# A change to a kernel

A Trainium2 kernel in Tile. Each change is traced through the code before it is run; then its result is given, and at the end why.

## The inputs

From the reference program:

~~~python
D_MODEL = 1024
BATCH = 1
SEQ = 512
DEPTH = 2
MLSTM_HEADS = 4
MLSTM_DH = 64
MLSTM_CHUNK = 64
CONV_K = 4
HGRN_HEADS = 4
HGRN_DK = 64
HGRN_DV = 64
HGRN_CHUNK = 32
SWA_Q_HEADS = 8
SWA_KV_HEADS = 2
SWA_DH = 64
WINDOW = 128
ROPE_THETA = 500000.0
ROT_DIM = SWA_DH // 4
D_FF = 4 * D_MODEL
PLE_DIM = 256
EPS = 1e-6
MLSTM_W = MLSTM_HEADS * MLSTM_DH
HGRN_KW = HGRN_HEADS * HGRN_DK
HGRN_VW = HGRN_HEADS * HGRN_DV
SWA_QW = SWA_Q_HEADS * SWA_DH
SWA_KVW = SWA_KV_HEADS * SWA_DH
MIX_W = MLSTM_W + HGRN_VW + SWA_QW
IN_SPLITS = (MLSTM_W, MLSTM_W, MLSTM_W, MLSTM_W, MLSTM_HEADS, MLSTM_HEADS,
             HGRN_KW, HGRN_KW, HGRN_VW, HGRN_VW, SWA_QW, SWA_KVW, SWA_KVW)
IN_W = 4 * MLSTM_W + 2 * MLSTM_HEADS + 2 * HGRN_KW + 2 * HGRN_VW + SWA_QW + 2 * SWA_KVW
HEAD_DIM = 64
MIX_WIDTH = D_MODEL
A_HEADS = 4
DIFF_QK_DIM = HEAD_DIM // 2
DIFF_V_DIM = HEAD_DIM
B_HEADS = 6
C_HEADS = 6
DILATED_PATTERNS = ((128, 1), (512, 4), (2048, 16))
Q_BLOCK = 128
D_FF_2 = 2816
def setup_inputs(seed=0):
    out = dict(first_inputs(seed))
    for name, value in second_inputs(seed + 1).items():
        if name != "x":
            out[name + "_2"] = value
    return out
def setup_inputs(seed=0):
    import zlib
    import numpy as np
    out = dict(_drawn_inputs(seed))
    spreads = {}
    factors = {'mlstm_conv_b': 6.907,
     'mlstm_norm_g': 3.499,
     'hgrn_lb_logits': 8.0,
     'hgrn_norm_g': 3.157,
     'swa_q_norm_g': 8.0,
     'swa_k_norm_g': 8.0,
     'swa_sinks': 5.84,
     'ple_norm_g': 7.245,
     'ple_post_norm_g': 2.716,
     'b_mod_2': 4.057,
     'g_attn_2': 8.0,
     'diff_lambda_2': 8.0,
     'subln_g_2': 36.64,
     'forget_bias_2': 30.765,
     'g_mlp_2': 8.0,
     'conv_b_2': 8.0,
     'g_final_2': 8.308}
    for name, (base, spread) in spreads.items():
        noise = np.random.default_rng([zlib.crc32(name.encode()), seed]).standard_normal(out[name].shape)
        drawn = base * np.exp(spread * noise) if base else spread * noise
        out[name] = jnp.asarray(drawn.astype(out[name].dtype))
    for name, factor in factors.items():
        out[name] = (out[name] * factor).astype(out[name].dtype)
    return out
~~~

## The kernel

This version passes the check below. Parts that the changes do not touch are left out, as marked.

~~~python
import math
from contextlib import ExitStack, contextmanager, nullcontext
import numpy as np
import concourse.bass as bass
import concourse.tile as tile
from concourse import mybir
F32 = mybir.dt.float32
F32R = mybir.dt.float32r
I32 = mybir.dt.int32
AF = mybir.ActivationFunctionType
ALU = mybir.AluOpType
AX = mybir.AxisListType
PSUM = bass.MemoryType.PSUM
DRAM = bass.MemoryType.DRAM
P = 128
S = 512
NT = S // P
D = 1024
NF = D // P
DEPTH = 2
EPS = 1e-6
SUB_EPS = 1e-5
PAUSES = {
# ... lines 24 to 27 left out
LAZY = (1,)
HALF_UP = (0,)
BIG = -1.0e30
SYNC = mybir.DependencyInfo(mybir.DependencyClass.Sync, mybir.DependencyReason.DATA)
HSLOT = 1024
FULL = (slice(0, S),)
HALVES = (slice(0, S // 2), slice(S // 2, S))
N_TOK1 = (256, 256, 256, 264, 256, 256, 256)
O_SWA, O_MV, O_HI, O_MO, O_HG = 0, 768, 1032, 1288, 1544
NB1 = sum(N_TOK1)
ROW1G = 256 + 256 + 64 + 64 + 8
SWA_ORDER = (0, 4, 1, 5, 2, 6, 3, 7)
# ... lines 40 to 44 left out
def _rows(ap, shape):
    return ap.broadcast_to(shape)
class Builder:
    def __init__(self, ctx, tc, d, out, cfg=None):
# ... lines 49 to 51 left out
        pool = lambda n, **k: ctx.enter_context(tc.tile_pool(name=n, bufs=1, **k))
        self.cp, self.gp, self.wp, self.sp = pool("cp"), pool("gp"), pool("wp"), pool("sp")
# ... lines 54 to 57 left out
        self.pend, self.nstart, self.sread, self.done = [], 0, None, {}
        xa = cp.tile([P, NF * S], F32, name="x")
# ... lines 60 to 66 left out
        self.ident = cp.tile([P, P], F32, name="ident")
        nc.gpsimd.dma_start(self.ident, d["c_ident"])
        self.ones = cp.tile([P, P], F32, name="ones")
        nc.vector.memset(self.ones, 1.0)
        self.R1 = cp.tile([P, S], F32, name="R1")
        self.rt1 = cp.tile([P, NT], F32, name="rt1")
        self.mod = [cp.tile([P, 48], F32, name=f"mod{l}") for l in range(DEPTH)]
        self.v1 = [self.load_vec(cp, "vec1", l, [P, 32], f"vec1_{l}", eng=nc.scalar) for l in range(DEPTH)]
    def pool(self, name):
        return self.tc.tile_pool(name=name, bufs=1, reuse_waits="tile")
    def slot(self, which, dt=F32):
        return self.gp.tile([P, S], dt, name="slot" + which, tag=which, bufs=16)
    @contextmanager
    def wide(self):
        old, self.banks = self.banks, ("mm", "S", "T")
        yield
        self.banks = old
    def mm(self):
        self.nmm += 1
        return self.ps(self.banks[self.nmm % len(self.banks)])
    def tmp(self):
        return self.sp.tile([P, S], F32, name="tmp", tag="tmp", bufs=4)
    def ps(self, tag, shape=(P, S), name=None):
        bufs = {'mm': 3, 'S': 2, 'T': 2, 'o': 1}[tag]
        return self.pp.tile(list(shape), F32, name=name or "ps_" + tag, tag="ps_" + tag, bufs=bufs)
    def rsqrt(self, pool, out, src, scale, eps, n, name, gp=False):
        nc = self.nc
        v = pool.tile([P, n], F32, name=name + "_v", tag="rs_v%d" % n, bufs=2)
        t = pool.tile([P, n], F32, name=name + "_t", tag="rs_t%d" % n, bufs=2)
# ... lines 96 to 107 left out
    def split(self, hi, lo, src, eng=None):
        nc = self.nc
        nc.scalar.copy(hi, src)
        nc.vector.tensor_tensor(lo, src, hi.bitcast(F32), ALU.subtract)
    def wload(self, name, idx, n, tiles=None, parts=2, ahead=True):
        nc, wp = self.nc, self.wp
        hs, step = [], n // parts
        if tiles:
            mt = [tiles() for _ in range(-(-n // S))]
        with self.tc.high_priority() if ahead else nullcontext():
            for j in range(parts):
                raw = wp.tile([P, HSLOT], F32, name="wr", tag="wr", bufs=3)[:, :step]
                nc.sync.dma_start(raw, self.d[name][idx][:, j * step:(j + 1) * step])
                if not tiles:
                    hi = wp.tile([P, HSLOT], F32R, name="wh", tag="wh", bufs=4)[:, :step]
                    lo = wp.tile([P, HSLOT], F32R, name="wl", tag="wl", bufs=4)[:, :step]
                    self.split(hi, lo, raw)
                    hs.append((hi, lo))
                    continue
                o = j * step
                while o < (j + 1) * step:
                    c = min(S - o % S, (j + 1) * step - o)
                    u = slice(o % S, o % S + c)
                    self.split(*(t[:, u] for t in mt[o // S]), raw[:, o - j * step:o - j * step + c])
                    o += c
        if not tiles:
            return lambda o, c: tuple(t[:, o % step:o % step + c] for t in hs[o // step])
        return lambda o, c: tuple(t[:, o % S:o % S + c] for t in mt[o // S])
    def mtile(self, pool):
        return (pool.tile([P, S], F32R, name="m_h", tag="m_h", bufs=self.nm),
                pool.tile([P, S], F32R, name="m_l", tag="m_l", bufs=self.nm))
    def mm3(self, out, prs):
        nc = self.nc
        n = len(prs)
        for i, (ah, al, bh, bl) in enumerate(prs):
            nc.tensor.matmul(out, ah, bh, start=i == 0, stop=False)
            nc.tensor.matmul(out, ah, bl, start=False, stop=False)
            m = nc.tensor.matmul(out, al, bh, start=False, stop=i == n - 1)
        return m.ins
    def feat_group(self, w, kt, ng, act, sink, m0=0, parts=FULL):
        for sl in parts:
            for m in range(ng):
                pt = self.mm()[:, :sl.stop - sl.start]
                self.mm3(pt, [w((m * kt + k) * P, P) + (act[k][0][:, sl], act[k][1][:, sl]) for k in range(kt)])
                self.tick(3 * kt * (sl.stop - sl.start))
                self.emit(sink, m0 + m, pt, sl)
    def tok_group(self, w, kt, c, act, sink, ts=range(NT)):
        for t in ts:
            pt = self.mm()[:, :c]
            tt = slice(t * P, t * P + P)
            self.done[t] = self.mm3(pt, [(act[k][0][:, tt], act[k][1][:, tt]) + w(k * c, c) for k in range(kt)])
            self.tick(3 * kt * c)
            self.emit(sink, t, pt)
    @contextmanager
    def held(self, left):
        self.late = []
        with self.wide():
            yield
        self.flush(left)
        late, self.late = self.late, None
        for sink, args in late:
            sink(*args)
    def emit(self, sink, *args):
        if self.late is None:
            sink(*args)
        else:
            self.late.append((sink, args))
    def start(self, steps):
        self.flush(1)
        next(steps)
        pause = PAUSES.get(self.nstart, (9000, 15000))
        self.nstart += 1
        self.pend.append([steps, 0.0, pause[0], pause[1]])
    def tick(self, work):
        if self.pend:
            self.pend[0][1] += work
            if self.pend[0][1] >= self.pend[0][2]:
                self.step()
    def step(self):
        self.pend[0][1:3] = 0.0, self.pend[0][3]
        try:
            next(self.pend[0][0])
        except StopIteration:
            self.pend.pop(0)
    def flush(self, left=0):
        while len(self.pend) > left:
            self.step()
    def norm_stats(self, xs, sl, R, rt, gp=True):
        nc = self.nc
        half = lambda tag, bufs: self.sp.tile([P, S // 2], F32, name=tag, tag=tag, bufs=bufs)
# ... lines 198 to 211 left out
        dg = self.sp.tile([P, S // 2 + 32], F32, name="n_dg", tag="n_dg", bufs=1)[:, 0:S // 2]
# ... lines 213 to 218 left out
    def load_vec(self, pool, name, idx, shape, tag, bufs=1, dt=F32, bc=None, eng=None):
        t = pool.tile(shape, dt, name=tag, tag=tag, bufs=bufs)
        src = self.d[name] if idx is None else self.d[name][idx]
        if bc:
            src = src.partition_broadcast(bc)
        (eng or self.nc.gpsimd).dma_start(t, src)
        return t
    def hsplit(self, act, g, sl):
        nc = self.nc
        for i in range(NF):
            h, l = act[i][0][:, sl], act[i][1][:, sl]
            nc.scalar.activation(h, self.x[i][:, sl], AF.Copy, scale=g[:, i:i + 1])
            nc.vector.scalar_tensor_tensor(l, self.x[i][:, sl], g[:, i:i + 1], h.bitcast(F32), ALU.mult, ALU.subtract)
    def pairs(self, sets):
        return [(self.slot(w, F32R), self.slot(w, F32R)) for w in sets]
    def pre_scaled(self, g, sets, R, rt, lazy=False):
        st = {}
        def half(sl):
            if not st:
                st["act"] = self.pairs(sets)
            self.hsplit(st["act"], g, sl)
            if lazy:
                yield
            yield from self.norm_stats(self.x, sl, R, rt)
        half.st = st
        return half
    def pre_normed(self, g, shift, sets):
        st, nc = {}, self.nc
        def half(sl):
            if not st:
                st["act"] = self.pairs(sets)
            yield from self.norm_stats(self.x, sl, self.R1, self.rt1)
            for i in range(NF):
                h, l = st["act"][i][0][:, sl], st["act"][i][1][:, sl]
                t = self.tmp()[:, sl]
                nc.vector.scalar_tensor_tensor(t, self.x[i][:, sl], g[:, i:i + 1], self.R1[:, sl], ALU.mult, ALU.mult)
                nc.scalar.activation(h, t, AF.Identity, bias=shift[:, i:i + 1])
                nc.vector.scalar_tensor_tensor(l, t, shift[:, i:i + 1], h.bitcast(F32), ALU.add, ALU.subtract)
        half.st = st
        return half
    def block1_consts(self, pool):
        nc, d = self.nc, self.d
        self.c_swam = self.load_vec(pool, "c_swam", None, [P, 256], "c_swam")
        self.c_lvl = self.load_vec(pool, "c_lvl", None, [P, 7 * 64], "c_lvl", dt=I32)
    def rope1(self, pool):
        nc = self.nc
        pos = pool.tile([P, NT], I32, name="pos")
        nc.gpsimd.dma_start(pos, self.d["posT"])
        inv = pool.tile([P, 8], F32, name="inv")
        nc.gpsimd.dma_start(inv, self.d["c_inv"].partition_broadcast(P))
        pf = pool.tile([P, NT], F32, name="pf")
        nc.vector.tensor_copy(pf, pos)
        ang = pool.tile([P, NT, 8], F32, name="ang")
# ... lines 272 to 274 left out
        k = pool.tile([P, NT * 8], F32, name="rk")
        r = pool.tile([P, NT * 8], F32, name="rr")
# ... lines 277 to 288 left out
        rc = pool.tile([P, NT * 8], F32, name="rc")
        gt = pool.tile([P, NT * 8], F32, name="rg")
# ... lines 291 to 295 left out
        self.cc = pool.tile([P, NT, 16], F32, name="cc")
        self.ss = pool.tile([P, NT, 16], F32, name="ss")
# ... lines 298 to 303 left out
    def pre_in1(self, l):
        X, _ = self.sets if l == 0 else self.sets[::-1]
        return self.pre_scaled(self.v1[l][:, 0:8], (X,) * NF, self.R1, self.rt1)
    def block1_layer(self, l, nxt):
# ... lines 308 to 313 left out
        _, Y = self.sets
# ... lines 315 to 322 left out
    def mixers1(self, l, mp, act, nxt):
        nc = self.nc
        X, Y = self.sets
# ... lines 326 to 329 left out
        def bias(off, n):
            t = mp.tile([P, 264], F32, name="brow", tag="brow", bufs=2)[:, :n]
            nc.gpsimd.dma_start(t, self.d["row1"][l, off:off + n].partition_broadcast(P))
            return t
        def tok_sink(off, n, dst):
            b = bias(off, n)
            return lambda t, pt: nc.vector.scalar_tensor_tensor(dst(t), pt, rt[:, t:t + 1], b, ALU.mult, ALU.add)
        yf = {}
        def feat_sink(base):
            def sink(m, pt, sl):
                j = base + m
                if j < 4:
                    t = self.slot(Y)
                    y = t
                else:
                    t = mp.tile([P, S + 4], F32, name=f"yf{j}")
                    y = t[:, 4:S + 4]
                nc.vector.tensor_tensor(y, pt, R, ALU.mult)
                nc.scalar.activation(y, y, AF.Identity, bias=fv[:, j:j + 1])
                yf[j] = t
            return sink
        def feat(g):
            self.feat_group(self.wload("w_f1", l * 4 + g, 8 * 256), 8, 2, act, feat_sink(2 * g))
        ysw = [mp.tile([P, 768], F32, name=f"ysw{t}") for t in range(NT)]
# ... lines 354 to 367 left out
        yhi = [mp.tile([P, 256], F32, name=f"yhi{t}") for t in range(NT)]
# ... lines 369 to 372 left out
        gm = [mp.tile([P, 256], F32, name=f"gm{t}") for t in range(NT)]
        gg = [mp.tile([P, 256], F32, name=f"gg{t}") for t in range(NT)]
        yv = [mp.tile([P, 4, 66], F32, name=f"yv{t}") for t in range(NT)]
        yg = [mp.tile([P, 8], F32, name=f"yg{t}") for t in range(NT)]
        w = self.wload("w_mv1", l, 8 * 264, parts=4)
        bmv = bias(O_MV, 264)
        def mv_sink(t, pt):
            h3 = lambda ap: ap.rearrange("p (h e) -> p h e", e=64)
            nc.vector.scalar_tensor_tensor(yv[t][:, :, 0:64], h3(pt[:, 0:256]), rt[:, t:t + 1], h3(bmv[:, 0:256]),
                                           ALU.mult, ALU.add)
            nc.gpsimd.memset(yv[t][:, :, 64:66], 1.0)
            nc.vector.scalar_tensor_tensor(yg[t], pt[:, 256:264], rt[:, t:t + 1], bmv[:, 256:264], ALU.mult, ALU.add)
# ... lines 385 to 404 left out
            def gate_sink(t, pt, b=b, dst=dst, silu=silu):
                z = dst[t]
                nc.vector.scalar_tensor_tensor(z, pt, rt[:, t:t + 1], b, ALU.mult, ALU.add)
                th = self.tmp()[:, 0:256]
                nc.scalar.activation(th, z, AF.Tanh, scale=0.5)
                if silu:
                    nc.vector.scalar_tensor_tensor(th, th, 1.0, z, ALU.add, ALU.mult)
                    nc.vector.tensor_tensor(z, th, gh[:, 256:512], ALU.mult)
                else:
                    nc.vector.scalar_tensor_tensor(z, th, 1.0, gh[:, 0:256], ALU.add, ALU.mult)
# ... lines 415 to 417 left out
        sub = lambda y, i: [y[t][:, i * P:i * P + P] for t in range(NT)]
        sink = lambda m, pt, sl: nc.vector.tensor_tensor(self.x[m][:, sl], self.x[m][:, sl], pt, ALU.add)
# ... lines 420 to 428 left out
        for sl in HALVES:
            self.feat_group(wo, 2, 8, act, sink, 0, (sl,))
            self.start(nxt(sl))
    def to_feat(self, which, src, tag="T"):
        nc = self.nc
        pt = self.ps(tag)
        for t in range(NT):
            nc.tensor.transpose(pt[:, t * P:t * P + P], src[t], self.ident)
        h, lo = self.slot(which, F32R), self.slot(which, F32R)
        self.split(h, lo, pt)
        return h, lo
    def swa(self, l, mp, sp, ysw, row):
# ... lines 441 to 443 left out
        gqk = sp.tile([P, 64], F32, name="gqk")
        nc.vector.tensor_tensor(gqk, gq, gk, ALU.mult)
        nc.vector.tensor_copy(gqk[:, 0:16], gk[:, 0:16])
        ssq = sp.tile([P, NT * 10], F32, name="sw_ssq")
# ... lines 448 to 453 left out
        rr = sp.tile([P, NT * 10], F32, name="sw_r")
        self.rsqrt(sp, rr, ssq, 1.0 / 64, EPS, NT * 10, "sw")
        rq8 = sp.tile([P, NT * 10], F32, name="sw_r8")
        nc.vector.tensor_scalar(rq8, rr, 0.125, None, ALU.mult)
        nq8 = sp.tile([P, NT * 10], F32, name="sw_n8")
        nc.vector.tensor_scalar(nq8, rr, -0.125, None, ALU.mult)
        nsk = sp.tile([P, 8], F32, name="sw_nsk")
        nc.vector.tensor_scalar(nsk, sinks, -1.0, None, ALU.mult)
        for t in range(NT):
# ... lines 463 to 469 left out
            a = sp.tile([P, 10, 16], F32, name="sw_a", tag="sw_a", bufs=1)
            b = sp.tile([P, 10, 16], F32, name="sw_b", tag="sw_b", bufs=1)
# ... lines 472 to 477 left out
        for f in range(5):
# ... lines 479 to 481 left out
            h = self.slot(self.sets[1]) if f < 2 else sp.tile([P, S], F32, name=f"sw_q{f}")
            nc.scalar.copy(h, pt)
            qs.append(h)
        for t in range(NT):
# ... lines 486 to 489 left out
            mx = sp.tile([P, 8], F32, name="sw_mx", tag="sw_mx", bufs=2)
            es = sp.tile([P, 8], F32, name="sw_es", tag="sw_es", bufs=2)
            den = sp.tile([P, 8], F32, name="sw_den", tag="sw_den", bufs=2)
            r8, n8 = rq8[:, t * 10:t * 10 + 8], nq8[:, t * 10:t * 10 + 8]
            po = self.ps("o")
            for j in range(8):
# ... lines 496 to 498 left out
                s = sp.tile([P, 256], F32, name="sw_s", tag="sw_s", bufs=3)[:, :w]
# ... lines 500 to 507 left out
                if j % 2 == 1:
                    pT = sp.tile([P, S], F32, name="sw_pT", tag="sw_pT", bufs=2)
# ... lines 510 to 522 left out
    def hgrn(self, l, mp, yf, yhi):
        nc = self.nc
        X, Y = self.sets
        sp = mp
        if l > 0:
            lg = self.load_vec(sp, "lb1", None, [P, 4], "lb1")
            lt = sp.tile([P, 16], F32, name="lb_t")
# ... lines 530 to 543 left out
        one = sp.tile([P, 1], F32, name="hg_one")
        nc.vector.memset(one, 1.0)
        q_, k_, G_, qG, kt_, eE = [], [], [], [], [], []
        for i in range(2):
# ... lines 548 to 552 left out
            G = self.slot(Y)
# ... lines 554 to 571 left out
            ee = sp.tile([P, NT], F32, name=f"hg_ee{i}")
# ... lines 573 to 584 left out
            kt = sp.tile([P, 3 * P], F32, name=f"hg_kt{i}")
            nc.scalar.copy(kt, pt[:, 0:3 * P])
            q_.append(q); k_.append(k); G_.append(G); qG.append(qg); kt_.append(kt); eE.append(ee)
        st = [[None] + [sp.tile([P, P], F32, name=f"hg_st{i}{c}") for c in range(3)] for i in range(2)]
# ... lines 589 to 602 left out
        A = [self.slot(Y) for h in range(4)]
# ... lines 604 to 610 left out
        for lev in range(8):
# ... lines 612 to 635 left out
            for i in range(2):
                kk, qq = ops[i]
                for c in range(NT):
                    o, u = i * 256 + c * 64, c * P
                    for r in (0, 64) if lev else (0,):
                        for hh, b in enumerate((0, 64)):
# ... lines 642 to 644 left out
                            if self.sread is not None:
                                self.tc.add_manual_dep(m.ins, self.sread.name, SYNC, reason="both banks")
# ... lines 647 to 665 left out
        for c in range(NT):
            cs = slice(c * P, c * P + P)
            po = self.ps("o")
            for i in range(2):
                if c > 0:
                    nc.tensor.matmul(po[:, i * P:i * P + P], qG[i][:, (c - 1) * P:c * P], st[i][c], start=True, stop=False)
                for hh in range(2):
                    h = 2 * i + hh
                    nc.tensor.matmul(po[:, h * 64:h * 64 + 64], A[h][:, cs], yhi[c][:, h * 64:h * 64 + 64],
                                     start=c == 0, stop=hh == 1 or c == 0)
            nc.scalar.copy(oS[c // 2][:, (c % 2) * 256:(c % 2) * 256 + 256], po[:, 0:256])
        ssq = sp.tile([P, 16], F32, name="hg_ssq")
        for u in range(2):
# ... lines 679 to 681 left out
        r = sp.tile([P, 16], F32, name="hg_r")
        self.rsqrt(sp, r, ssq, 1.0 / 64, EPS, 16, "hg")
        self.hgo = oS, r
    def hgrn_out(self, gg):
        oS, r = self.hgo
        for u in range(2):
            o3 = oS[u].rearrange("p (a e) -> p a e", e=64)
            self.nc.vector.tensor_tensor(o3, o3, r[:, u * 8:u * 8 + 8].unsqueeze(2).broadcast_to([P, 8, 64]), ALU.mult)
        for t in range(NT):
            o = (t % 2) * 256
            self.nc.vector.tensor_tensor(gg[t], oS[t // 2][:, o:o + 256], gg[t], ALU.mult)
    def mlstm(self, l, mp, sp, yf, yv, yg, fv, fb):
        nc = self.nc
        X, Y = self.sets
        pi, pf = self.ps("T"), self.ps("T")
        for t in range(NT):
            tt = slice(t * P, t * P + P)
            nc.tensor.transpose(pi[0:4, tt], yg[t][:, 0:4], self.ident)
            nc.tensor.transpose(pf[0:4, tt], yg[t][:, 4:8], self.ident)
        one = sp.tile([4, 1], F32, name="ml_one")
        nc.vector.memset(one, 1.0)
        f, e = [sp.tile([P, S], F32, name="ml_W", tag="ml_W", bufs=2)[0:4, :] for _ in range(2)]
        a, M = [sp.tile([P, S], F32, name=n, tag=n, bufs=1)[0:4, :] for n in ("ml_P0", "ml_Md")]
# ... lines 705 to 716 left out
        md = self.dp.tile([1, 4 * S], F32, name=f"ml_md{l}")
        nc.gpsimd.dma_start(md.rearrange("o (h s) -> (o h) s", h=4), M)
        pc = self.ps("T")
        for t in range(NT):
            tt = slice(t * P, t * P + P)
            nc.tensor.transpose(pc[:, t * 4:t * 4 + 4], a[:, tt], self.ident[0:4, 0:4])
            nc.tensor.transpose(pc[:, 16 + t * 4:20 + t * 4], nm[:, tt], self.ident[0:4, 0:4])
        ac = sp.tile([P, 32], F32, name="ml_ac")
        nc.vector.tensor_copy(ac, pc[:, 0:32])
        guard = sp.tile([P, 16], F32, name="ml_gd")
        nc.scalar.activation(guard, ac[:, 16:32], AF.Exp)
        cw, cb = fv[:, 8:24], fv[:, 24:28]
        cw2 = sp.tile([P, 16], F32, name="ml_cw")
        cb2 = sp.tile([P, 4], F32, name="ml_cb")
# ... lines 731 to 735 left out
        for i in (0, 2, 1, 3):
            y = yf[4 + i]
            nc.vector.memset(y[:, 0:4], 0.0)
            z = sp.tile([P, S], F32, name="ml_W", tag="ml_W", bufs=2)
# ... lines 740 to 743 left out
            th = sp.tile([P, S], F32, name="ml_W", tag="ml_W", bufs=2)
# ... lines 745 to 749 left out
        nS = sp.tile([P, NT, 4, 66], F32, name="ml_nS")
        self.mlo = nS, guard
        yield
        for h in range(4):
# ... lines 754 to 758 left out
            Md = sp.tile([P, NT, P], F32, name="ml_Md", tag="ml_Md", bufs=1)
            nc.gpsimd.affine_select(Md, Mb.rearrange("p (c t) -> p c t", t=P), [[0, NT], [1, P]], ALU.is_ge, 1.0e30,
                                    base=0, channel_multiplier=-1)
            for j in range(NT):
                w = S - j * P
                js = slice(j * P, j * P + P)
                pt = self.ps("ST"[j % 2])[:, :w]
                self.done["head", h] = nc.tensor.matmul(pt, k[b:b + 64, js], q[b:b + 64, j * P:S], start=True, stop=True).ins
                W = sp.tile([P, S], F32, name="ml_W", tag="ml_W", bufs=2)[:, :w]
                aj = ac[:, j * 4 + h:j * 4 + h + 1]
# ... lines 769 to 771 left out
                Pj = sp.tile([P, w], F32, name=f"ml_P{j}", tag=f"ml_P{j}", bufs=1)
                nc.vector.tensor_tensor(Pj, pt, W, ALU.mult)
                Ps.append(Pj)
            po = self.ps("T")
            for t in range(NT):
                for j in range(t + 1):
                    nc.tensor.matmul(po[:, t * 66:t * 66 + 66], Ps[j][:, (t - j) * P:(t - j) * P + P], yv[j][:, h, :],
                                     start=j == 0, stop=j == t)
            nc.scalar.copy(nS[:, :, h, :], po[:, 0:264].rearrange("p (t e) -> p t e", e=66))
            yield
    def mlstm_out(self, mp, sp, gm):
# ... lines 783 to 785 left out
        r = sp.tile([P, 16], F32, name="ml_r")
# ... lines 787 to 789 left out
        ssq = sp.tile([P, 16], F32, name="ml_ssq")
# ... lines 791 to 796 left out
        rs = sp.tile([P, 16], F32, name="ml_rs")
# ... lines 798 to 804 left out
    def mlp1(self, l, fp, act, nxt):
        nc, d = self.nc, self.d
        X, Y = self.sets
# ... lines 808 to 810 left out
        def up(c):
            out = []
            def sink(m, pt, sl):
                r = self.tmp()[:, sl]
                nc.scalar.activation(r, pt, AF.Relu)
                nc.vector.tensor_tensor(r, r, r, ALU.mult)
                if c == 7:
                    nc.vector.tensor_tensor(r, r, R2[:, sl], ALU.mult)
                if not sl.start:
                    out.append(self.mtile(fp))
                h, lo = out[m]
                self.split(h[:, sl], lo[:, sl], r)
            ld = lambda g: self.wload("w_up1", l * 16 + c * 2 + g, 8 * 256)
            if c or l not in HALF_UP:
                for g in range(2):
                    self.feat_group(ld(g), 8, 2, act, sink, 2 * g)
            else:
                ws = [ld(g) for g in range(2)]
                for left, sl in zip((1, 0), HALVES):
                    for g in range(2):
                        self.feat_group(ws[g], 8, 2, act, sink, 2 * g, (sl,))
            acts[c] = out
        yt = lambda: fp.tile([P, S], F32, name="yacc", tag="yacc", bufs=NF)
        yacc = [yt() for m in range(NF)]
        R2 = self.R1
        R = fp.tile([P, S], F32, name="g_R")
        rt = fp.tile([P, NT], F32, name="g_rt")
        pre = self.pre_scaled(vec[:, 16:24], (X,) * NF, R, rt)
        def down(c):
            def sink(m, pt, sl):
                if c == 7:
                    nc.vector.tensor_tensor(self.x[m][:, sl], self.x[m][:, sl], pt, ALU.add)
# ... lines 843 to 849 left out
                if c == 6:
                    nc.vector.tensor_tensor(yacc[m], yacc[m], R2, ALU.mult)
                    nc.vector.tensor_tensor(self.x[m], self.x[m], yacc[m], ALU.add)
            ws = [self.wload("w_dn1", l * 16 + c * 2 + g, 4 * 512) for g in range(2)]
            for sl in HALVES if c == 7 else FULL:
                for g in range(2):
                    self.feat_group(ws[g], 4, 4, acts[c], sink, 4 * g, (sl,))
                if c == 7:
                    self.start(pre(sl))
# ... lines 859 to 866 left out
        for k in range(2):
            raw = self.tmp()
            nc.gpsimd.dma_start(raw, d["pT"][l][:, k * S:k * S + S])
            h, lo = self.mtile(fp)
            self.split(h, lo, raw)
# ... lines 872 to 879 left out
        def enorm(sl):
            yield from self.norm_stats(ee, sl, Re, rt)
            for m in range(NF):
                nc.vector.scalar_tensor_tensor(ee[m][:, sl], ee[m][:, sl], gh[:, m:m + 1], Re[:, sl], ALU.mult, ALU.mult)
        def gsink(m, pt, sl):
            z = self.tmp()[:, sl]
            nc.vector.tensor_tensor(z, pt, R[:, sl], ALU.mult)
            nc.scalar.activation(z, z, AF.Tanh, scale=0.5)
            nc.vector.scalar_tensor_tensor(ee[m][:, sl], z, 1.0, ee[m][:, sl], ALU.add, ALU.mult)
            nc.vector.tensor_tensor(self.x[m][:, sl], self.x[m][:, sl], ee[m][:, sl], ALU.add)
        w = self.wload("w_pp1", l, 2 * 1024)
        for sl in HALVES:
            self.feat_group(w, 2, 8, pe, lambda m, pt, sl: nc.scalar.copy(ee[m][:, sl], pt), 0, (sl,))
            self.start(enorm(sl))
        ws = [self.wload("w_pg1", l * 4 + g, 8 * 256, (lambda: self.mtile(fp)) if g >= 2 else None) for g in range(4)]
        for sl in HALVES:
            if not sl.start:
                with self.held(1):
                    for g in range(2):
                        self.feat_group(ws[g], 8, 2, act, gsink, 2 * g, (sl,))
            for g in range(0 if sl.start else 2, 4):
                self.feat_group(ws[g], 8, 2, act, gsink, 2 * g, (sl,))
            if nxt:
                self.flush()
                self.start(nxt(sl))
    def mod_done(self, l, pool):
        nc, mod = self.nc, self.mod[l]
        vec = self.load_vec(pool, "vec2", l, [P, 64], "vec2")
        nc.vector.tensor_tensor(mod, mod, vec[:, 16:64], ALU.add)
        nc.vector.scalar_tensor_tensor(mod[:, 8:16], mod[:, 8:16], 1.0, vec[:, 0:8], ALU.add, ALU.mult)
        nc.vector.scalar_tensor_tensor(mod[:, 32:40], mod[:, 32:40], 1.0, vec[:, 8:16], ALU.add, ALU.mult)
        nc.vector.tensor_scalar(mod[:, 40:48], mod[:, 40:48], 0.5, None, ALU.mult)
    def silu_c(self, pool, after):
        nc = self.nc
        self.sc = pool.tile([P, D], F32, name="sc")
        nc.scalar.copy(self.sc[:, 0:1], after[:, 0:1])
        nc.gpsimd.dma_start(self.sc, self.d["c_row"].partition_broadcast(P))
        th = pool.tile([P, D], F32, name="sc_th", tag="wm", bufs=2)
        nc.scalar.activation(th, self.sc, AF.Tanh, scale=0.5)
        nc.vector.scalar_tensor_tensor(self.sc, th, 1.0, self.sc, ALU.add, ALU.mult)
        nc.vector.tensor_scalar(self.sc, self.sc, 0.5, None, ALU.mult)
    def mod_part(self, l, pool, j0, j1):
        nc = self.nc
        for j in range(j0, j1):
            w = pool.tile([P, D], F32, name="wm", tag="wm", bufs=2)
            nc.sync.dma_start(w, self.d["w_mod"][l][:, j * D:j * D + D])
            nc.vector.tensor_tensor_reduce(w, w, self.sc, 1.0, 0.0, ALU.mult, ALU.add, accum_out=self.mod[l][:, j:j + 1])
    def block2_consts(self, pool):
        nc = self.nc
        lv = lambda n, w: self.load_vec(pool, n, None, [P, w], n)
        self.c_caus = lv("c_caus", S)
        self.c_dil = lv("c_dil", S)
        self.ra = lv("c_ropea", NT * 64)
        self.rb = lv("c_ropeb", NT * 128)
    def pre_in2(self, l):
        return self.pre_normed(self.mod[l][:, 8:16], self.mod[l][:, 0:8], ("A",) * NF)
    def block2_layer(self, l, pre, nxt):
        mid = self.pre_normed(self.mod[l][:, 32:40], self.mod[l][:, 24:32], ("A",) * 6 + ("B",) * 2)
        with self.pool(f"b2m{l}") as mp:
            self.mixers2(l, mp, pre.st["act"], mid)
        if self.cfg.get("stop") == ("mix2", l):
            return
        with self.pool(f"b2f{l}") as fp, self.wide():
            self.mlp2(l, fp, mid.st["act"], nxt)
    def rope_group(self, mp, pt, t, tab, half, nh):
        nc = self.nc
        w = nh * 2 * half
        a = mp.tile([P, 256], F32, name="rp_a", tag="rp_a", bufs=6)[:, :w]
        b = mp.tile([P, 256], F32, name="rp_b", tag="rp_b", bufs=2)[:, :w]
# ... lines 949 to 957 left out
    def rope_proj(self, mp, w, act, tab, half, dst):
        nc = self.nc
        a = {}
        def sink(t, pt):
            a[t] = self.rope_group(mp, pt, t, tab, half, 128 // half)
        self.tok_group(w, 8, 256, act, sink)
        for f in range(2):
            tp = self.ps("mm")
            for t in range(NT):
                nc.tensor.transpose(tp[:, t * P:t * P + P], a[t][:, f * P:f * P + P], self.ident)
            nc.scalar.copy(dst[f], tp)
    def score_pair(self, qk, ws):
        nc = self.nc
        pts = [self.ps("S")[:, :ws] for _ in range(2)]
        for u, (q, k, row) in enumerate(qk):
            i = nc.tensor.matmul(pts[u], q, k, start=True, stop=True, tile_position=None if row is None else (row, 0))
            if not u and self.sread is not None:
                self.tc.add_manual_dep(i.ins, self.sread.name, SYNC, reason="pair")
        return pts
    def softmax_pair(self, mp, qk, t, in1s, scale):
# ... lines 978 to 981 left out
        for pt, in1 in zip(pts, in1s):
            s = mp.tile([P, S], F32, name="at_s", tag="at_s", bufs=5)[:, :w]
            st = mp.tile([P, 2], F32, name="at_st", tag="at_st", bufs=8)
            i = nc.vector.tensor_tensor_reduce(s, pt, in1, -scale, 3.0e38, ALU.add, ALU.min, accum_out=st[:, 0:1])
            self.sread = i.ins
            nc.scalar.activation(s, s, AF.Exp, bias=st[:, 0:1], scale=-1.0, accum_out=st[:, 1:2])
            out.append((s, st[:, 1:2]))
        return out
    def pv(self, mp, s, t, po, v):
        nc = self.nc
        w = (t + 1) * P
        tp = self.ps("T")
        for c in range(t + 1):
            nc.tensor.transpose(tp[:, c * P:c * P + P], s[:, c * P:c * P + P], self.ident)
        pT = mp.tile([P, S], F32, name="at_pT", tag="at_pT", bufs=3)[:, :w]
        nc.scalar.copy(pT, tp[:, :w])
        for c in range(t + 1):
            nc.tensor.matmul(po, pT[:, c * P:c * P + P], v(c), start=c == 0, stop=c == t)
    def pv2(self, mp, ss, t, po, v):
        nc = self.nc
        w = (t + 1) * P
        pTs = []
        for s in ss:
            tp = self.ps("T")
            for c in range(t + 1):
                nc.tensor.transpose(tp[:, c * P:c * P + P], s[:, c * P:c * P + P], self.ident)
            pT = mp.tile([P, S], F32, name="at_pT", tag="at_pT", bufs=3)[:, :w]
            nc.scalar.copy(pT, tp[:, :w])
            pTs.append(pT)
        for c in range(t + 1):
            for u, pT in enumerate(pTs):
                nc.tensor.matmul(po[u * 64:u * 64 + 64], v(c, u), pT[:, c * P:c * P + P], start=c == 0, stop=c == t,
                                 tile_position=(0, u * 64))
    def out_scaled(self, dst, po, rden, n):
        nc = self.nc
        pr = self.ps("T")
        rb = self.tmp()[:, 0:n * P]
        nc.vector.tensor_copy(rb.rearrange("p (h e) -> p h e", e=64), rden.unsqueeze(2).broadcast_to([P, 2 * n, 64]))
        for i in range(n):
            nc.tensor.transpose(pr[:, i * P:i * P + P], rb[:, i * P:i * P + P], self.ident)
        nc.scalar.copy(rb, pr[:, 0:n * P])
        nc.vector.tensor_tensor(dst, po[:, 0:n * P], rb, ALU.mult)
    def parts_of(self, which, ys, i):
        h, lo = self.slot(which, F32R), self.slot(which, F32R)
        for t in range(NT):
            tt = slice(t * P, t * P + P)
            self.split(h[:, tt], lo[:, tt], ys[t][:, i * P:i * P + P])
        return h, lo
    def mixers2(self, l, mp, act, nxt):
        nc = self.nc
        X, Y = "A", "B"
# ... lines 1033 to 1038 left out
        qk = [self.slot(Y) for m in range(6)]
        ws = [self.wload("w_c2", l * 3 + g, 8 * 256, bpair if g == 2 else None, ahead=g < 2) for g in range(3)]
        qk_sink = lambda m, pt, sl: nc.scalar.copy(qk[m][:, sl], pt)
        for left, sl in zip((1, 0), HALVES):
            self.flush(left)
            for g in range(3):
                self.feat_group(ws[g], 8, 2, act, qk_sink, 2 * g, (sl,))
        yc = [mp.tile([P, 390], F32, name=f"yc{t}") for t in range(NT)]
        w = self.wload("w_cv2", l, 8 * 390, parts=4)
        self.tok_group(w, 8, 390, act, lambda t, pt: nc.scalar.copy(yc[t], pt))
        pf = self.ps("o")
        for t in range(NT):
            nc.tensor.transpose(pf[0:6, t * P:t * P + P], yc[t][:, 384:390], self.ident)
        f = mp.tile([6, S], F32, name="fg_f")
        e = mp.tile([6, S], F32, name="fg_e")
        one = mp.tile([6, 1], F32, name="fg_one")
# ... lines 1055 to 1062 left out
        fd = self.dp.tile([1, 6 * S], F32, name=f"fg_d{l}")
        nc.gpsimd.dma_start(fd.rearrange("o (h s) -> (o h) s", h=6), f)
        qka = [self.slot(Y) for m in range(4)]
        for g in range(2):
            w = self.wload("w_a2", l * 2 + g, 8 * 256)
            self.rope_proj(mp, w, act, self.ra, 16, qka[2 * g:2 * g + 2])
        for t in reversed(range(NT)):
            po = self.ps("o")
            den = mp.tile([P, 6], F32, name="at_den", tag="at_den", bufs=2)
            for i in range(3):
                pair, ss = [], []
                for h in (2 * i, 2 * i + 1):
                    fbt = mp.tile([P, S], F32, name="fg_b", tag="fg_b", bufs=3)
# ... lines 1076 to 1078 left out
                    pair.append(fbt[:, :w])
                with self.tc.issue_after(self.done[1]) if t == NT - 1 else nullcontext():
                    both = self.softmax_pair(mp, [(qk[i][b:b + 64], qk[3 + i][b:b + 64], None) for b in (0, 64)], t, pair, 0.125)
                for u, (s, dn) in enumerate(both):
                    nc.vector.reciprocal(den[:, 2 * i + u:2 * i + u + 1], dn)
                    ss.append(s)
                self.pv2(mp, ss, t, po[:, i * P:i * P + P], lambda c, u: yc[c][:, (2 * i + u) * 64:(2 * i + u) * 64 + 64])
            self.out_scaled(yc[t][:, 0:384], po, den, 3)
        ya = [mp.tile([P, 256], F32, name=f"ya{t}") for t in range(NT)]
        w = self.wload("w_av2", l, 8 * 256)
        self.tok_group(w, 8, 256, act, lambda t, pt: nc.scalar.copy(ya[t], pt))
        lam = mp.tile([P, 4], F32, name="lam")
        junk = mp.tile([P, 32], F32, name="lam_j")
# ... lines 1092 to 1098 left out
        for t in reversed(range(NT)):
            po = self.ps("o")
            den = mp.tile([P, 4], F32, name="df_den", tag="df_den", bufs=2)
            msk = self.c_caus[:, (3 - t) * P:]
            for h in range(4):
# ... lines 1104 to 1108 left out
                c = mp.tile([P, 1], F32, name="df_c", tag="df_c", bufs=4)
                nc.vector.reciprocal(c, d1)
                nc.vector.scalar_tensor_tensor(c, c, d0, lam[:, 2:3], ALU.mult, ALU.mult)
                nc.vector.scalar_tensor_tensor(s0, s1, c, s0, ALU.mult, ALU.add)
                self.pv(mp, s0, t, po[:, h * 64:h * 64 + 64], lambda c: ya[c][:, h * 64:h * 64 + 64])
            o3 = ya[t].rearrange("p (h e) -> p h e", e=64)
            nc.vector.tensor_tensor(o3, po[:, 0:256].rearrange("p (h e) -> p h e", e=64),
                                    den.unsqueeze(2).broadcast_to([P, 4, 64]), ALU.mult)
            sq = self.tmp()[:, 0:256].rearrange("p (h e) -> p h e", e=64)
            nc.scalar.activation(sq, o3, AF.Square)
            ssq = mp.tile([P, 4], F32, name="df_ssq", tag="df_ssq", bufs=2)
            nc.vector.tensor_reduce(ssq, sq, AX.X, ALU.add)
            r = mp.tile([P, 4], F32, name="df_r", tag="df_r", bufs=2)
            self.rsqrt(mp, r, ssq, 1.0 / 64, SUB_EPS, 4, "df")
            for h in range(4):
                a = ya[t][:, h * 64:h * 64 + 64]
                nc.vector.scalar_tensor_tensor(a, a, r[:, h:h + 1], gs, ALU.mult, ALU.mult)
        qkb = [self.slot(Y) for m in range(6)]
        for g in range(3):
            w = self.wload("w_b2", l * 3 + g, 8 * 256)
            self.rope_proj(mp, w, act, self.rb, 32, qkb[2 * g:2 * g + 2])
        yb = [mp.tile([P, 384], F32, name=f"yb{t}") for t in range(NT)]
        w = self.wload("w_bv2", l, 8 * 384, parts=4)
        self.tok_group(w, 8, 384, act, lambda t, pt: nc.scalar.copy(yb[t], pt))
        sub = lambda y, i: [y[t][:, i * P:i * P + P] for t in range(NT)]
        act = [self.parts_of(X, yc, i) for i in range(3)] + [self.to_feat(X, sub(ya, i)) for i in range(2)]
        def attend(t):
            po = self.ps("o")
            den = mp.tile([P, 6], F32, name="at_den", tag="at_den", bufs=2)
            for i in range(3):
                ss = []
                msk = self.c_dil[:, (3 - t) * P:]
                for u, (s, dn) in enumerate(self.softmax_pair(
                        mp, [(qkb[i][b:b + 64], qkb[3 + i][b:b + 64], None) for b in (0, 64)], t, (msk, msk), 0.125)):
                    nc.vector.reciprocal(den[:, 2 * i + u:2 * i + u + 1], dn)
                    ss.append(s)
                self.pv2(mp, ss, t, po[:, i * P:i * P + P], lambda c, u: yb[c][:, (2 * i + u) * 64:(2 * i + u) * 64 + 64])
                self.tick(6000)
            self.out_scaled(yo[t], po, den, 3)
        yo = [self.slot(X)[:, 0:384] for t in range(NT)]
        wo = None
        def sink(m, pt, sl):
            nc.vector.scalar_tensor_tensor(self.x[m][:, sl], pt, mod[:, 16 + m:17 + m], self.x[m][:, sl],
                                           ALU.mult, ALU.add)
        for sl in HALVES:
            ts = range(sl.start // P, sl.stop // P)
            for t in ts:
                attend(t)
            if wo is None:
                for g in range(4):
                    self.feat_group(self.wload("w_oa2", l * 4 + g, 5 * 256), 5, 2, act, sink, 2 * g)
                wo = self.wload("w_ob2", l, 3 * 1024, parts=3)
                aa = [(self.slot(Y, F32R), self.slot(Y, F32R)) for _ in range(3)]
            for t in ts:
                tt = slice(t * P, t * P + P)
                for i in range(3):
                    self.split(aa[i][0][:, tt], aa[i][1][:, tt], yo[t][:, i * P:i * P + P])
            self.feat_group(wo, 3, 8, aa, sink, 0, (sl,))
            self.start(nxt(sl))
    def mlp2(self, l, fp, act, nxt):
        nc = self.nc
        mod = self.mod[l]
        self.nm = 12
        cv = fp.tile([P, 4 * NF2 + 24], F32, name="conv2")[:, 0:4 * NF2]
        nc.gpsimd.dma_start(cv, self.d["conv2"][l])
        acts = {}
        offs = np.cumsum((0,) + CH2)
        chunk = [c for c in range(len(CH2)) for _ in range(CH2[c])]
        def up1(j, w, parts):
            cw = cv[:, 4 * j:4 * j + 4]
            gp = fp.tile([P, S + 2], F32, name="c_g", tag="c_g", bufs=2)
            z = self.tmp()
            h, lo = self.mtile(fp)
            nc.gpsimd.memset(gp[:, 0:2], 0.0)
            def sink(m, pt, sl):
                a, b = sl.start, sl.stop
                zz = z[:, sl]
# ... lines 1186 to 1196 left out
            for sl in parts:
                yield lambda: self.feat_group(w, 8, 2, act, sink, 0, (sl,))
            acts.setdefault(chunk[j], []).append((h, lo))
        NH = 3
        bpair = lambda: self.pairs("B")[0]
        def up(c):
            js = range(offs[c], offs[c + 1])
            if c == 0:
                two = [up1(j, self.wload("w_up2", l * NF2 + j, 8 * 256, bpair if j == 2 else None), HALVES) for j in js[:NH]]
                for left, sl in zip((1, 0), HALVES):
                    self.flush(left)
# ... lines 1208 to 1212 left out
            for j in js:
                for u in up1(j, self.wload("w_up2", l * NF2 + j, 8 * 256), FULL):
                    u()
        def down(c):
            def sink(m, pt, sl):
                nc.vector.scalar_tensor_tensor(self.x[m][:, sl], pt, mod[:, 40 + m:41 + m], self.x[m][:, sl],
                                               ALU.mult, ALU.add)
            kt = CH2[c]
            ld = lambda g: self.wload(f"w_dn2_{kt}", l * CH2.count(kt) * 4 + (c % 2) * 4 + g, kt * 256,
                                      (lambda: self.mtile(fp)) if c == 3 and g >= 2 else None)
            if c < 3:
                for g in range(4):
                    self.feat_group(ld(g), kt, 2, acts[c], sink, 2 * g)
                return
            ws = [ld(g) for g in range(4)]
            for sl in HALVES:
                for g in range(4):
                    self.feat_group(ws[g], kt, 2, acts[c], sink, 2 * g, (sl,))
                if nxt:
                    self.start(nxt(sl))
# ... lines 1233 to 1257 left out
    def dump(self):
        for i in range(NF):
            self.nc.sync.dma_start(self.out[:, i * S:(i + 1) * S], self.x[i])
def build(tc, d, out, cfg=None):
    with ExitStack() as ctx:
        b = Builder(ctx, tc, d, out, cfg)
        cfg = cfg or {}
        l1, l2 = cfg.get("l1", [0, 1]), cfg.get("l2", [0, 1])
        fin = None if cfg.get("nofinal") else b.final()
        pre = b.pre_in2(l2[0]) if l2 else None
        with b.pool("b1c") as pool:
            b.c1 = pool
            b.block1_consts(pool)
            for l in l1:
# ... lines 1272 to 1275 left out
                b.block1_layer(l, nxt)
        with b.pool("b2c") as pool:
            if l2:
                b.block2_consts(pool)
# ... lines 1280 to 1286 left out
def _grp(w, widths, kind):
    K, N = w.shape
    out, o = [], 0
    for c in widths:
        g = w[:, o:o + c].reshape(K // P, P, c).transpose(1, 0, 2)
        if kind == "f":
            g = g.reshape(P, K // P, c // P, P).transpose(0, 2, 1, 3)
        out.append(g.reshape(P, -1))
        o += c
    assert o == N
    return out
def _feat(v):
    return v.reshape(-1, P).T
def pack(inp):
    a = {k: np.asarray(v) for k, v in inp.items()}
    f = {}
    f["xT"] = a["x"][0].T.reshape(NF, P, S).transpose(1, 0, 2).reshape(P, -1)
    f["pT"] = a["p"][:, 0].transpose(0, 2, 1).reshape(DEPTH, 2, P, S).transpose(0, 2, 1, 3).reshape(DEPTH, P, -1)
    f["posT"] = a["positions"][0].reshape(NT, P).T
    f["vec1"] = np.stack([np.concatenate([_feat(a[n][l]) for n in
# ... lines 1307 to 1347 left out
    cat = lambda *u: np.concatenate(u)
    n2 = {n: [] for n in ("w_c2", "w_cv2", "w_b2", "w_bv2", "w_a2", "w_av2", "w_oa2", "w_ob2", "w_up2", "w_dn2_6",
                          "w_dn2_5", "row2", "conv2")}
    for l in range(DEPTH):
# ... lines 1352 to 1358 left out
        wo = a["w_out_2"][l]
        n2["w_oa2"] += _grp(np.concatenate([wo[640:1024], wo[0:256]]), (256,) * 4, "f")
        n2["w_ob2"] += _grp(wo[256:640], (1024,), "f")
        ug = a["w_up_2"][l].reshape(D, 2, NF2, P)[:, ::-1].transpose(0, 2, 1, 3).reshape(D, -1)
# ... lines 1363 to 1398 left out
def kernel(**inputs):
    import concourse.bacc as bacc
    from concourse.bass_utils import run_bass_kernel_spmd
    arrays = pack(inputs)
    nc = bacc.Bacc("TRN2", target_bir_lowering=False, num_devices=1)
    d = {k: nc.dram_tensor(k, v.shape, mybir.dt.from_np(v.dtype), kind="ExternalInput").ap() for k, v in arrays.items()}
    out = nc.dram_tensor("outT", (P, NF * S), F32, kind="ExternalOutput").ap()
    with tile.TileContext(nc, schedule_with_timeline_sim=True) as tc:
        build(tc, d, out)
    r = run_bass_kernel_spmd(nc, [arrays], core_ids=[0])
    o = r.results[0]["outT"].reshape(P, NF, S).transpose(2, 1, 0).reshape(1, S, D)
    return np.ascontiguousarray(o)
~~~

## The check

Each version is built for the chip and then run in the instruction-level simulator with its race detector on. The run must end, and the outputs must be finite and agree with the reference within bounds. A version can fail by a data race, a semaphore race, a deadlock, NaN or inf, wrong values, a read of memory that it has not written, or a refusal by the build. The simulator fills memory that was never written with NaN and refuses most reads of bytes that still belong to an earlier tile. Tile gives a tile its slot at its first write; tiles of one tag take their slots in the order in which the code first writes them, while other ready work may be reordered; a deadlock over slots is found when the kernel is built.

## Change 1, to the kernel above

~~~diff
--- before.py
+++ after.py
@@ -1010,8 +1010,9 @@
             pTs.append(pT)
         for c in range(t + 1):
             for u, pT in enumerate(pTs):
-                nc.tensor.matmul(po[u * 64:u * 64 + 64], v(c, u), pT[:, c * P:c * P + P], start=c == 0, stop=c == t,
-                                 tile_position=(0, u * 64))
+                m = nc.tensor.matmul(po[u * 64:u * 64 + 64], v(c, u), pT[:, c * P:c * P + P], start=c == 0, stop=c == t,
+                                     tile_position=(0, u * 64))
+        self.done["pv"] = m.ins
     def out_scaled(self, dst, po, rden, n):
         nc = self.nc
         pr = self.ps("T")
@@ -1131,7 +1132,7 @@
         w = self.wload("w_bv2", l, 8 * 384, parts=4)
         self.tok_group(w, 8, 384, act, lambda t, pt: nc.scalar.copy(yb[t], pt))
         sub = lambda y, i: [y[t][:, i * P:i * P + P] for t in range(NT)]
-        act = [self.parts_of(X, yc, i) for i in range(3)] + [self.to_feat(X, sub(ya, i)) for i in range(2)]
+        act = [self.parts_of(X, yc, i) for i in range(3)]
         def attend(t):
             po = self.ps("o")
             den = mp.tile([P, 6], F32, name="at_den", tag="at_den", bufs=2)
@@ -1155,10 +1156,15 @@
             for t in ts:
                 attend(t)
             if wo is None:
+                act += [self.to_feat(X, sub(ya, i)) for i in range(2)]
                 for g in range(4):
-                    self.feat_group(self.wload("w_oa2", l * 4 + g, 5 * 256), 5, 2, act, sink, 2 * g)
+                    ww = self.wload("w_oa2", l * 4 + g, 5 * 256)
+                    self.feat_group(ww, 5, 2, act, sink, 2 * g, FULL if g < 3 else (sl,))
                 wo = self.wload("w_ob2", l, 3 * 1024, parts=3)
                 aa = [(self.slot(Y, F32R), self.slot(Y, F32R)) for _ in range(3)]
+            else:
+                with self.tc.issue_after(self.done["pv"]):
+                    self.feat_group(ww, 5, 2, act, sink, 6, (sl,))
             for t in ts:
                 tt = slice(t * P, t * P + P)
                 for i in range(3):
~~~

### Trace

1. The diff, hunk by hunk.
 - `pv2`: the matmul result is kept in `m`, and `self.done["pv"] = m.ins` records the last matmul of each call. Operands, `tile_position` and flags are unchanged.
 - `act`: the two `to_feat(X, sub(ya, i))` entries leave the first list, so it holds three pairs (6 slots of tag `slot` "A").
 - First-half branch: the two `to_feat` calls come after `attend(0)` and `attend(1)`. The weights are bound to `ww`, and for `g == 3` the group runs only on `(sl,)`, columns 0..255.
 - New `else`: in the second half, under `issue_after(self.done["pv"])`, the group for `m` = 6, 7 runs on columns 256..511 with the same `ww`. Tags touched: `wh`/`wl` (4 buffers each), `ps_mm`, "A" (16) and `x[6]`, `x[7]`.

2. The key. Does `self.done["pv"]` exist and name a sensible instruction at the read? `pv2` runs three times per `attend`, so after `attend(3)` it holds the last matmul of that call (`t` = 3, `c` = 3, `u` = 1). The string does not collide with the integer keys written by `tok_group` or with `("head", h)`. The edge goes from a TensorE instruction to later TensorE instructions. This closes on the line `self.done["pv"] = m.ins`.

3. The arithmetic. Is each output column added exactly once? For `g` = 0..2, `FULL` covers `m` = 0..5 with all 512 columns. For `g` = 3 the first trip gives `m` = 6, 7 on 0..255. The second trip calls with `m0` = 6, `ng` = 2 on 256..511. `w((m * kt + k) * P, P)` uses the local `m` = 0, 1, so the same weight blocks are read. The sum into `x` is complete before `nxt(sl)` for each half starts, and the first-half `nxt` reads only columns 0..255. No value is lost.

4. `to_feat` later. Who writes `ya` before it? `ya[t]` is finished in the differential loop, long before, and nothing between writes it. `to_feat` uses `ps("T")` and four "A" slots. The slots of tag "A" are then first written in the order: six from `parts_of`, `yo[0]`, `yo[1]`, four from `to_feat`, `yo[2]`, `yo[3]`, with the `nxt` tiles somewhere among the last ones. Fourteen of 16 without `nxt`, so this fits so far.

5. Lifetime of `ww`. How many `wh` slots are held at once? `wload` makes one `wh` and one `wl` tile per part, with `bufs=4`.
 - `ww` for `g` = 3: `n` = 1280, `parts` = 2, `step` = 640, two tiles, call them a0 and a1. Local `m` = 0 reads offsets 0..639 (a0), and `m` = 1 reads 640..1279 (a1).
 - `wo`: `n` = 3072, `parts=3`, `step` = 1024, three tiles b0, b1, b2.
 Previously the last reads of a0 and a1 came before any use of `wo`, so both were released when needed. Now the second-half `feat_group(ww, ...)` reads them, and a tile's release depends on all its accessors. From the load of `wo` on, a0, a1, b0, b1, b2 are wanted: five tiles in four slots. So b2 can be written only after a0 is released, which is after the second-half matmuls of `m` = 6.

6. Who needs b2 first? `self.feat_group(wo, 3, 8, aa, sink, 0, (sl,))` in the first half. Its block index is `m * 3 + k`, and eight blocks of 128 fit a part.
 - `m` = 0: blocks 0, 1, 2, all in b0.
 - `m` = 4: blocks 12, 13, 14, in b1.
 - `m` = 5: blocks 15 (b1), 16, 17 (b2).
 - `m` = 6: blocks 18..20, and `m` = 7: blocks 21..23, all in b2.
 So `m` = 5 begins its accumulation and then stops at block 16. `m` = 6 and `m` = 7 cannot make their first write at all.

7. Could the scheduler simply run the second-half `ww` matmuls earlier, freeing a0? They come later in the code, but other ready work may be reordered. Two things matter: the `issue_after` edge and the PSUM slots.
 The edge asks for the last `pv2` matmul of `attend(3)`. `attend(2)` and `attend(3)` read `qkb` and `yb`, not `wo`, so on this ground alone they might pass ahead.
 PSUM: `feat_group` takes `self.mm()`, which is `self.ps(...)` with a tag from `self.banks`. Tiles of one tag are first written in code order. The code order of the `mm()` tiles is: `wo` first half `m` = 0..7, then the second-half `ww` group. The `ww` tiles therefore take their slots only after `wo` `m` = 6 and `m` = 7 have been first written. Those wait for b2.

8. Does the default of `self.banks`, set in a left-out part of `__init__`, undo this? With only "mm", both `m` = 6 and `m` = 7 stand before the `ww` tile in its tag. With two tags in rotation, `m` = 6 and `m` = 7 are consecutive and cover both, so whichever tag the first `ww` tile has, one of them is ahead of it. `wide` is what raises the set to three tags, and `mixers2` runs outside the `wide()` of `mlp2`. The block holds for either default.

9. The cycle, in order: b2 waits for the slot of a0. a0 waits for the second-half `ww` matmuls of `m` = 6. Those wait for a PSUM slot that follows the first write of `wo` `m` = 6 or 7. That write reads b2. Each link is forced by a buffer count, by the slot order or by a read of the tile. `high_priority` on `wload` changes when the copy into b2 is preferred, not whether a slot is free.

10. Remaining place: tag "A" against `nxt`. `act` (10 slots) formerly ended in the first half. Now it lives until the late group, while the first half of `nxt`, stepped by `self.tick(6000)` inside `attend(2)` and `attend(3)`, wants 12 "A" slots. If its writes come before `yo[2]`, `out_scaled` cannot release the only `ps_o` bank, `attend(3)` cannot reach its `pv2`, and the late group never issues. The number of yields in `norm_stats` and the values of `PAUSES` are left out, so this second cycle stays possible, not shown.

11. Weighing. Indices, values and the new key are sound, and no unordered access was found. The `wh`/`wl` count (five tiles, four buffers) with the `mm()` slot order forms a cycle on every schedule. The "A" pressure is a second, conditional one. Slots are assigned at build, so the scheduler is expected to run out of work that can proceed and report a deadlock there, before any value is computed.

Verdict before the run: it deadlocks (chance of passing: 4 in 100).

### Result

The version deadlocked.

~~~text
DeadlockException: Deadlock detected!
Tile wh_16993 (needed by I-16995, InstTensorCopy from kernel.py::110) is waiting for a slot of tag 'wh' (without tag= or offset=, a tile's tag is its name) of pool 'wp' (bufs=4); all of that tag's slots are held by wh_16935, wh_16941, wh_16981, wh_16987.
Tile wr_17598 (needed by I-17599, InstDMACopy from kernel.py::120) is waiting for a slot of tag 'wr' (without tag= or offset=, a tile's tag is its name) of pool 'wp' (bufs=3); all of that tag's slots are held by wr_16991, wr_17586, wr_17592.
Tile at_s_17387 (needed by I-17389, InstCustomDveAnt from kernel.py::985) is waiting for a slot of tag 'at_s' (without tag= or offset=, a tile's tag is its name) of pool 'b2m0' (bufs=5); all of that tag's slots are held by at_s_17276, at_s_17280, at_s_17312, at_s_17316, at_s_17383.
If the tiles on a line above must be live at the same time, raise bufs= for their tag or give some of them another tag.
  line 1412, in kernel: with tile.TileContext(nc, schedule_with_timeline_sim=True) as tc:
~~~

## Trying a fix

Step 5 found this fault. The message's wh_16993, needed by the copy I-16995 through line 110, is b2; wh_16935 and wh_16941 are a0 and a1, wh_16981 and wh_16987 are b0 and b1. Keeping only a1 for the late group leaves four live tiles.

~~~diff
--- before.py
+++ after.py
@@ -1160,10 +1160,12 @@
                 for g in range(4):
                     ww = self.wload("w_oa2", l * 4 + g, 5 * 256)
-                    self.feat_group(ww, 5, 2, act, sink, 2 * g, FULL if g < 3 else (sl,))
+                    self.feat_group(ww, 5, 2 if g < 3 else 1, act, sink, 2 * g)
+                last = lambda o, c: ww(5 * P + o, c)
+                self.feat_group(last, 5, 1, act, sink, 7, (sl,))
                 wo = self.wload("w_ob2", l, 3 * 1024, parts=3)
                 aa = [(self.slot(Y, F32R), self.slot(Y, F32R)) for _ in range(3)]
             else:
                 with self.tc.issue_after(self.done["pv"]):
-                    self.feat_group(ww, 5, 2, act, sink, 6, (sl,))
+                    self.feat_group(last, 5, 1, act, sink, 7, (sl,))
             for t in ts:
                 tt = slice(t * P, t * P + P)
~~~

Output block 6 now finishes in the first half, so a0 is released and b2 gets its slot; a1, b0, b1 and b2 fill the four buffers exactly. Offset 640 selects block 7 and every column is still added once. The remaining risk is tag "A": ten act slots stay live beside the next norm's twelve. If those are written before yo[2], a second cycle shows. The tile numbers suggest a later write in layer 0. Chance of passing: 72 in 100.

The patched version passed the check.

The pass confirms that a late group reading only `a1` fits the four buffers, and that the "A" cycle does not arise in the patched version, which was not run on a chip. The patch cures the fault for the check. It gives up the late half of output block 6; block 7 keeps its own. The forecast's remark that "The tile numbers suggest a later write" was a guess at left-out lines.

## Why change 1 failed

A buffer is freed only after all accessors of its tile, and tiles of one tag are first written in code order; both rules are Tile's. Before the change, the last reads of both `g` = 3 weight parts stood before every use of `wo`, so the load of `wo` never depended on a reader that came after it. The change puts the last reader of a0 behind `attend(3)`, through the `issue_after` edge, and behind the first-half `wo` groups in the order of the `mm()` tiles, while those groups need b2.

On a chip. The build stops while the instructions are being ordered, so no program exists and nothing reaches a chip.

The trace in hindsight. Step 5 decided it: its count of "five tiles in four slots" holds, as do the 640 and 1024 columns per part, block 16 as the first in the third part, and the "A" counts of steps 4 and 10.

Step 8 rests on the left-out default of `self.banks`: its argument covers one or two tags, not three. Step 9's cycle and step 11's "on every schedule" inherit that. The message names no PSUM tile, so it does not show that link of the cycle. Its `at_s` line shows that the second-half attention, which the `issue_after` edge waits for, had stopped as well; step 7 only said that it might pass ahead, and step 9 leaves this edge out. Why the attention stopped rests on lines that are left out.

The deadlock message lists no "A" tile as waiting. The patched version still keeps the ten `act` slots until the late group and passes, so step 10's second cycle, left there as possible, does not close in it.

To carry over. When a weight group is moved past a later load of the same tag, count the tiles of both that are then live against `bufs`, and check whether the moved readers themselves come after work that needs the blocked tile.
